# A change to a kernel

A Trainium2 kernel in raw Bass. Each change is traced through the code before it is run; then its result is given, and at the end why.

## The inputs

From the reference program:

~~~python
D_MODEL = 1024
BATCH = 1
SEQ = 512
DEPTH = 2
HEAD_DIM = 64
N_HEADS_A = D_MODEL // HEAD_DIM
WIDTH_A = N_HEADS_A * HEAD_DIM
N_Q_HEADS_B = D_MODEL // HEAD_DIM
N_KV_HEADS_B = 4
GROUP_B = N_Q_HEADS_B // N_KV_HEADS_B
WIDTH_B = N_Q_HEADS_B * HEAD_DIM
KV_WIDTH_B = N_KV_HEADS_B * HEAD_DIM
WINDOW = 128
Q_BLOCK = 128
ROT_DIM = HEAD_DIM // 4
ROPE_THETA = 500000.0
EPS = 1e-6
N_A_LAYERS = DEPTH // 2
N_B_LAYERS = DEPTH - N_A_LAYERS
DEPTH_2 = 1
D_MIX = D_MODEL
HG_HEADS = 4
HG_DK = 128
HG_DV = 128
HG_WIDTH = HG_HEADS * HG_DV
HG_CHUNK = 64
SA_HEADS = 4
SA_HEAD_DIM = 64
SA_WIDTH = SA_HEADS * SA_HEAD_DIM
IDX_HEADS = 8
IDX_DIM = 32
IDX_TOPK_MAX = 256
IDX_TOPK_DIV = 4
CV_WIDTH = D_MIX - HG_WIDTH - SA_WIDTH
CV_WIDTH_FILTER = 31
D_FF = 4 * D_MODEL
N_MOD = 6
NEG_BIG = -1e30
TINY = 1e-30
D_IN = sum(IN_SIZES)
_drawn_inputs = setup_inputs
def setup_inputs(seed=0):
    out = dict(first_inputs(seed))
    for name, value in second_inputs(seed + 1).items():
        if name != "x":
            out[name + "_2"] = value
    return out
def setup_inputs(seed=0):
    import zlib
    import numpy as np
    out = dict(_drawn_inputs(seed))
    spreads = {}
    factors = {'norm_a_g': 7.429,
     'b_forget': 4.405,
     'qnorm_a_g': 8.0,
     'knorm_a_g': 8.0,
     'kv_norm_g': 8.0,
     'knorm_b_g': 8.0,
     'norm_b_g': 8.0,
     'qnorm_b_g': 8.0,
     'sinks': 64.0,
     'norm_mix_w_2': 31.368,
     'hg_onorm_w_2': 64.0,
     'cv_b_2': 200.0,
     'cv_ln_w_2': 200.0,
     'cv_ln_b_2': 200.0,
     'ada_b_2': 7.212,
     'norm_mlp_w_2': 8.0,
     'cv_w_2': 12.502,
     'mlp_w1_2': 7.846,
     'mlp_w2_2': 7.245}
    for name, (base, spread) in spreads.items():
        noise = np.random.default_rng([zlib.crc32(name.encode()), seed]).standard_normal(out[name].shape)
        drawn = base * np.exp(spread * noise) if base else spread * noise
        out[name] = __import__('jax').numpy.asarray(drawn.astype(out[name].dtype))
    for name, factor in factors.items():
        out[name] = (out[name] * factor).astype(out[name].dtype)
    return out
~~~

## The kernel

This version passes the check below. Parts that the changes do not touch are left out, as marked.

~~~python
import math
import numpy as np
import concourse.bass as bass
from concourse import mybir
from contextlib import ExitStack
D = 1024
SEQ = 512
P = 128
KT = D // P
NQ = SEQ // P
DH = 64
WIDTH_A = 1024
EPS = 1e-6
SLOTS = 4
AHEAD = 3
# ... lines 16 to 20 left out
VEC = {}
# ... lines 22 to 25 left out
N_VEC = _at
# ... lines 27 to 37 left out
class Unit:
    def __init__(self, base, j=0, i=0, per=0):
        self.n = i * per + (base + j)
        self.slot = (base + j) % SLOTS
        self.of_slot = i * (per // SLOTS) + (base + j) // SLOTS
        self.of_pair = i * (per // 2) + (base + j) // 2
        self.bank = (base + j) % 2
        self.of_bank = i * (per // 2) + (base + j) // 2
def wait(eng, sem, value):
    if not isinstance(value, int) or value > 0:
        eng.wait_ge(sem, value)
# ... lines 49 to 67 left out
        self.eng, self.sem, self.base, self.here, self.i, self.per = eng, sem, 0, 0, 0, 0
# ... lines 69 to 73 left out
def repeated(eng, turns, body, link=None, first=0):
    start = link.here if link else 0
    body(first)
    if turns - first > 1:
        if link:
            per = link.here - start
            link.base += link.here - per
            link.here = 0
            link.per = per
            link.base -= per * first
            with eng.Fori(first + 1, turns) as i:
                link.i = i
                body(i)
                assert link.here == per or per == 0, (link.here, per)
            link.base += per * (turns - 1) + per
            link.here = 0
            link.i = link.per = 0
        else:
            with eng.Fori(first + 1, turns) as i:
                body(i)
def build(nc, a, out):
# ... lines 95 to 97 left out
    with ctx:
        def sb(name, shape, dt=f32):
            return ctx.enter_context(nc.sbuf_tensor(name, shape, dt))
        sems = {}
        def sem(name):
            counter, base = AFTER.get(name, (name, 0))
            if counter not in sems:
                sems[counter] = ctx.enter_context(nc.semaphore(counter))
            return sems[counter]
        def since(name):
            return AFTER.get(name, (name, 0))[1]
        def mark(name, count):
            return sem(name), count + since(name)
# ... lines 111 to 113 left out
        w32 = sb("w32", [P, 2, KT, P])
        wH, wL = sb("wH", [P, SLOTS, KT, P], f32r), sb("wL", [P, SLOTS, KT, P], f32r)
        adaw = sb("adaw", [P, 2, KT, P])
# ... lines 117 to 119 left out
        causal = band[:, 1, :]
        ones = sb("ones", [P, P])
# ... lines 122 to 128 stand in the diff
        sinkb = sb("sinkb", [P, 16])
        cs = sb("cs", [P, 2, SEQ])
# ... lines 131 to 140 left out
        qraw, kraw, vraw = sb("qraw", [P, SEQ]), sb("kraw", [P, SEQ]), sb("vraw", [P, SEQ])
# ... lines 142 to 151 left out
        vb = sb("vb", [P, 4, NQ, DH])
        kg, vg = kn, vp[:, :, 0:DH]
        c_dram = nc.dram_tensor("c_dram", [16, SEQ], f32).ap()
# ... lines 155 to 168 stand in the diff
        svp = vb[:, :, :, :].rearrange("p a b c -> p (a b c)").rearrange("p (q d) -> p q d", q=NQ)
        ca, cb, cth2 = [rms[:, 1, :], rinv[:, 1, :]], tmp, sq
# ... lines 171 to 187 left out
        S = [ctx.enter_context(nc.psum_tensor(f"S{n}", [P, SEQ], f32)) for n in range(2)]
        T = [ctx.enter_context(nc.psum_tensor(f"T{n}", [P, SEQ], f32)) for n in range(2)]
        O = ctx.enter_context(nc.psum_tensor("O", [P, SEQ], f32))
        N = ctx.enter_context(nc.psum_tensor("N", [P, SEQ], f32))
        w_here = [sem(f"w_here{n}") for n in range(2)]
        w_hi, w_lo, gemm_done = sem("w_hi"), sem("w_lo"), sem("gemm_done")
        UA, UOA, UKV, UB, UOB, UI, UH, UOM, UM = 1, 33, 41, 45, 61, 69, 82, 98, 106
        NU = UM + 4 * 16
        def cols(w, c):
            return w[0, :, bass.ds(c, P)].rearrange("(k p) n -> p k n", p=P)
        block = ctx.enter_context(nc.Block())
        A_AT = [0, P, 3 * P, 6 * P]
# ... lines 200 to 203 left out
        def _(sp):
            sp.dma_start(xin, a["x"][0].rearrange("(q p) d -> p q d", p=P)).then_inc(sem("x_here"), 16)
            for name, rows in VEC_ROWS:
                t = a[name]
                flat = t.rearrange("(r p) -> r p", p=P) if len(t.shape) == 1 else t.rearrange("a (r p) -> (a r) p", p=P)
                sp.dma_start(vecs[VEC[name]:VEC[name] + rows, :], flat).then_inc(sem("vec_here"), 16)
            for n, name in enumerate(["qnorm_a_g", "knorm_a_g", "qnorm_b_g", "knorm_b_g"]):
                t = a[name]
                col = t.rearrange("(p o) -> p o", o=1) if len(t.shape) == 1 else t.rearrange("o p -> p o")
                for half in range(2):
                    sp.dma_start(gains[half * DH:(half + 1) * DH, n:n + 1], col).then_inc(sem("vec_here"), 16)
            sp.dma_start(bfg[:, :], a["b_forget"].rearrange("o p -> p o")).then_inc(sem("vec_here"), 16)
            sp.dma_start(taps[:, :], a["cv_w_2"].rearrange("o t (c p) -> (o t c) p", p=P)).then_inc(sem("vec_here"), 16)
            sp.dma_start(sinkb[:, :], a["sinks"][0:1, :].partition_broadcast(P)).then_inc(sem("vec_here"), 16)
            sp.dma_start(posi[:, :], a["positions"].rearrange("(a s) -> a s", a=1).partition_broadcast(P)
                         ).then_inc(sem("pos_here"), 16)
# ... lines 220 to 244 stand in the diff
            def group_b(g):
# ... lines 246 to 259 stand in the diff
            def head(t):
                for j, c in enumerate((1, 0, 2, 3)):
                    load_unit(Unit(UH, j, t, 4), cols(wi, t * P + 512 * c))
            for t in range(4):
                head(t)
            for n in range(8):
                load_unit(Unit(UOM, n), cols(a["w_out_2"], n * P))
# ... lines 267 to 273 left out
            sp.wait_ge(sem("o_stored"), 16 * NQ)
        @block.gpsimd
        def _(pool):
            g = nc.gpsimd
            link = Link(pool, sem("pool_link"))
            g.memset(ones[:, :], 1.0).then_inc(sem("const"), 1)
# ... lines 280 to 300 left out
            def split_lo(u):
                pool.wait_ge(w_hi, u.n + 1)
                wait(pool, gemm_done, u.n - (SLOTS - 1))
                g.tensor_tensor(wL[:, u.slot], w32[:, u.slot % 2], wH[:, u.slot].bitcast(f32),
                                ALU.subtract).then_inc(w_lo, 1)
            def split_next(u):
                if u.n + AHEAD < NU:
                    split_lo(Unit(u.n + AHEAD))
# ... lines 309 to 340 stand in the diff
            link(g.iota(jj, pattern=[[0, P]], base=0, channel_multiplier=1),
# ... lines 342 to 371 left out
            def differences(t, steps):
                for step in steps:
# ... lines 374 to 380 left out
                    wait(pool, sem("h_x"), (t * 9 + (step - 1 if step > 1 else 0)) + since("h_x"))
                    if step == 1:
                        pool.wait_ge(sem("h_diff"), t * 9 + 1 + since("h_diff"))
                        whole = lambda x: x.rearrange("p (c k) -> p c k", c=4)
                        g.tensor_tensor(whole(dd[:, 1, :]), whole(gf)[:, :, P - 1:P].broadcast_to((P, 4, P)), whole(gf),
                                        ALU.subtract).then_inc(sem("h_diff"), 1)
# ... lines 387 to 394 left out
                    else:
                        g.tensor_tensor(d[:, :, 1, :], c[:, :, 1, :], mid, ALU.subtract).then_inc(sem("h_diff"), 1)
# ... lines 397 to 416 left out
        mm = nc.tensor.matmul
        v, s = nc.vector, nc.scalar
        def rsqrt_scalar(link, which, scale, taken, done):
            link(s.activation(rinv[:, which, :], N[:, :], ACT.Ln, bias=epsc[:, 0:1], scale=scale))
            s.activation(rms[:, which, :], N[:, :], ACT.Identity, bias=epsc[:, 0:1], scale=scale).then_inc(taken, 1)
# ... lines 422 to 431 left out
        def square(act, key, k, x_ready, before=0):
# ... lines 433 to 494 left out
        FIRST, SECOND = range(KT // 2), range(KT // 2, KT)
# ... lines 496 to 517 left out
        def take_logits(dve, ph, t, h, bias, blocks=range(NQ)):
            for q in blocks:
                w = (q + 1) * P
                dve.wait_ge(sem(f"{ph}_scores"), t * 8 + (4 * h + q + 1) + since(f"{ph}_scores"))
                if q == 0:
                    wait(dve, sem(f"{ph}_exps"), t * 8 + 4 * h + since(f"{ph}_exps"))
                v.memset(stat[:, h, 0, q:q + 1], 0.0)
                v.tensor_tensor_reduce(out=logits[:, A_AT[q]:A_AT[q] + w], in0=S[q % 2][:, 0:w], in1=bias(h, q),
                                       scale=-1.0, scalar=HUGE, op0=ALU.add, op1=ALU.min,
                                       accum_out=stat[:, h, 1, q:q + 1]).then_inc(sem(f"{ph}_logits"), 1)
# ... lines 528 to 535 left out
        def normalise(dve, link, ph, t, h):
            for q in range(NQ):
                w = (q + 1) * P
                dve.wait_ge(sem(f"{ph}_exps"), t * 8 + (4 * h + q + 1) + since(f"{ph}_exps"))
                link(v.reciprocal(stat[:, h, 3, q:q + 1], stat[:, h, 2, q:q + 1]))
                v.tensor_scalar(probs[:, A_AT[q]:A_AT[q] + w], probs[:, A_AT[q]:A_AT[q] + w],
                                stat[:, h, 3, q:q + 1], None, ALU.mult).then_inc(sem(f"{ph}_probs"), 1)
# ... lines 543 to 552 left out
        def take_turned(dve, ph, t, h):
            for kt in range(NQ):
                dve.wait_ge(sem(f"{ph}_pT"), t * 8 + (4 * h + kt + 1) + since(f"{ph}_pT"))
                if kt == 0:
                    wait(dve, sem(f"{ph}_o"), t * 2 + h + since(f"{ph}_o"))
                v.tensor_copy(probsT[:, AT_AT[kt]:AT_AT[kt] + SEQ - kt * P], T[kt % 2][:, 0:SEQ - kt * P]
                              ).then_inc(sem(f"{ph}_pT_out"), 1)
# ... lines 560 to 567 left out
        def raw_scalar(act, ph, n, which, u, dst, used):
            act.wait_ge(gemm_done, u.n + 1)
            if used is not None:
                wait(act, *used)
            s.activation(sq[:, which, :], G[u.bank][:, :], ACT.Square).then_inc(sem(f"{ph}_sq{which}"), 1)
            s.activation(dst[:, :], G[u.bank][:, :], ACT.Copy).then_inc(sem(f"{ph}_raw{which}"), 1)
        def sum_tensor(pe, ph, n, which, n_free):
# ... lines 575 to 577 left out
            mm(N[:, :], pair1[:, :], sq[:, which, :], start=True, stop=True).then_inc(sem(f"{ph}_sum{which}"), 1)
# ... lines 579 to 581 left out
        def normed_vector(dve, link, ph, n, which, src, dst, gain, used, done):
# ... lines 583 to 586 left out
            v.scalar_tensor_tensor(out=dst, in0=src[:, :], scalar=gains[:, gain:gain + 1], in1=rinv[:, which, :],
                                   op0=ALU.mult, op1=ALU.mult).then_inc(done, 1)
        def gate_vector(dve, ph, t, z, th, o_ready):
# ... lines 590 to 592 left out
            v.tensor_tensor(og[:, :], O[:, :], sg[:, :], ALU.mult).then_inc(sem(f"{ph}_gated"), 1)
# ... lines 594 to 597 left out
        def gated_high(act, ph, t, H):
            act.wait_ge(sem(f"{ph}_gated"), t + 1 + since(f"{ph}_gated"))
            s.activation(H[:, bass.ds(t, 1), :], og[:, :].unsqueeze(1), ACT.Copy).then_inc(sem(f"{ph}_gated_hi"), 1)
        def gated_low(dve, ph, t, H, L):
            dve.wait_ge(sem(f"{ph}_gated_hi"), t + 1 + since(f"{ph}_gated_hi"))
            v.tensor_tensor(L[:, bass.ds(t, 1), :], og[:, :].unsqueeze(1), H[:, bass.ds(t, 1), :].bitcast(f32),
                            ALU.subtract).then_inc(sem(f"{ph}_gated_lo"), 1)
        def add_output(dve, ph, unit, gate=None, key=None):
            for n in range(KT):
                u = unit(n)
                dve.wait_ge(gemm_done, u.n + 1)
                if gate is None:
                    v.tensor_tensor(xT[:, n, :], G[u.bank][:, :], xT[:, n, :], ALU.add).then_inc(sem(f"x_{ph}"), 1)
                else:
                    v.scalar_tensor_tensor(out=xT[:, n, :], in0=G[u.bank][:, :], scalar=modT[:, gate + n:gate + n + 1],
                                           in1=xT[:, n, :], op0=ALU.mult, op1=ALU.add).then_inc(sem(f"x_{ph}"), 1)
                if key and n:
# ... lines 615 to 627 stand in the diff
                pe.wait_ge(sem("b_q"), t + 1)
            wait(pe, sem("b_exps"), t * 8 + 4 * h)
            for q in range(NQ):
                at = [0, P, 0, 2 * P][q]
                w, k0 = B_W[q], max(q - 1, 0) * P
                mm(S[q // 2][:, at:at + w], qn[lo:hi, q * P:(q + 1) * P], kg[lo:hi, k0:k0 + w], start=True, stop=False)
# ... lines 634 to 644 left out
        def exps_b(act, t, h, head):
            act.wait_ge(sem("b_negmax"), t * 2 + (h + 1))
            wait(act, sem("b_pT"), t * 4 + 2 * h)
            for q in range(NQ):
                at = [0, P, 0, 2 * P][q]
# ... lines 650 to 670 left out
        def take_turned_b(dve, t, h):
            for n, w in ((0, 4), (1, 3)):
# ... lines 673 to 675 left out
                v.tensor_copy(probsT[:, n * 512:n * 512 + w * P], T[n][:, 0:w * P]).then_inc(sem("b_pT_out"), 1)
        def mix_b(pe, t, h):
            if h == 0:
                wait(pe, sem("b_gated"), t)
# ... lines 680 to 686 left out
        def _(pe):
# ... lines 688 to 697 left out
            nc.tensor.transpose(O[:, 192:254], taps[:, :], ident[0:62, 0:62]).then_inc(sem("vec_turned"), 1)
# ... lines 699 to 708 left out
            def pair_a(t, attend=True):
                def half(j, part, free):
                    gemm(pe, Unit(UA, j, t, 4), hi1, lo1, free, part=part)
                def attention(step, *args, **blocks):
                    if attend:
                        step(pe, "a", t - 1, *args, **blocks)
# ... lines 715 to 727 stand in the diff
                half(2, SECOND, None)
                if attend:
                    mix_values(pe, "a", t - 1, 0, v_a, mark("a_gated", t - 1))
                sum_tensor(pe, "a", t, 0, mark("a_sum1_taken", t))
                half(3, FIRST, mark("a_raw1", t + 1))
                attention(turn_probs, 1, blocks=(0, 1))
                sum_tensor(pe, "a", t, 1, mark("a_sum0_taken", t + 1))
                half(3, SECOND, None)
# ... lines 736 to 742 stand in the diff
            scores(pe, "a", 7, 0, True)
            scores(pe, "a", 7, 1, True)
            for h in range(2):
                turn_probs(pe, "a", 7, h)
                mix_values(pe, "a", 7, h, v_a, mark("a_gated", 7))
            for n in range(8):
# ... lines 749 to 755 stand in the diff
                     mark("lo_kv", 0) if n == 0 else None)
                if n in (1, 2):
                    sum_tensor(pe, "bk", 0, n - 1, mark("bk_sum0_taken", 1) if n == 2 else None)
                if n in (2, 3):
                    pe.wait_ge(sem("bk_normed"), n - 1)
                    pe.wait_ge(sem("bk_sum1_taken" if n == 2 else "bk_turn_taken"), 1)
                    mm(N[:, :], turnm[:, :], tmp[:, n - 2, :], start=True, stop=True).then_inc(sem("bk_turned"), 1)
# ... lines 763 to 769 left out
            def pair_b(t, attend, first):
                u0, u1, n = t["u"][0], t["u"][1], t["n"]
                free0 = mark("bv_raw", 1) if first else mark("b_raw0", n)
                free1 = mark("bv_raw", 2) if first else mark("b_zraw", n)
                gemm(pe, u0, hi2, lo2, free0, mark("lo_b", 0) if first else None, part=FIRST)
# ... lines 775 to 788 stand in the diff
                mm(N[:, :], turnm[:, :], qraw[:, :], start=True, stop=True).then_inc(sem("b_turned"), 1)
                if attend:
                    turn_b(pe, n - 1, 1)
                    mix_b(pe, n - 1, 1)
            def group_b(g):
                static = isinstance(g, int)
                pair_b(dict(n=g * 2, u=(Unit(UB, 0, g, 4), Unit(UB, 1, g, 4)), gprev=g), not (static and g == 0), static and g == 0)
                pair_b(dict(n=g * 2 + 1, u=(Unit(UB, 2, g, 4), Unit(UB, 3, g, 4)), gprev=g + 1), True, False)
# ... lines 797 to 803 left out
            turn_b(pe, 7, 1)
            mix_b(pe, 7, 1)
# ... lines 806 to 813 stand in the diff
                     mark("lo_mix", 0) if n == 0 else None)
            gemm(pe, Unit(UI, 3), hi2, lo2, mark("i_raw", 2))
            pe.wait_ge(sem("i_raw"), 3)
            for q in range(NQ):
                last = nc.tensor.transpose(T[0][:, q * P:(q + 1) * P], vraw[:, q * P:(q + 1) * P], ident[:, :])
# ... lines 819 to 879 left out
            def sum_h(t):
# ... lines 881 to 884 left out
                mm(N[:, :], ones[:, :], sq[:, 0, :], start=True, stop=True).then_inc(sem("h_sum"), 1)
# ... lines 886 to 973 left out
        def _(act):
            link = Link(act, sem("act_link"))
            s.preload_act_table_set("natural_log_exp_and_others")
            def split_hi(u):
                act.wait_ge(w_here[u.slot % 2], u.of_pair * 16 + 16)
                wait(act, gemm_done, u.n - (SLOTS - 1))
                s.activation(wH[:, u.slot], w32[:, u.slot % 2], ACT.Copy).then_inc(w_hi, 1)
# ... lines 981 to 993 left out
            cond = vecT[:, VEC["c_2"]:VEC["c_2"] + KT]
            silu_scalar_1(act, link, "c", 0, cond, cth[:, :])
            silu_scalar_2(act, "c", 0, cth[:, :])
            act.wait_ge(gemm_done, 1)
# ... lines 998 to 1004 left out
            def load_c(t):
# ... lines 1006 to 1008 left out
                act.dma_start(cbias[:, :, :], c_dram[bass.ds(t * 2, 2), :].partition_broadcast(P)
                              ).then_inc(sem("c_here"), 16)
            def pair_a(t, attend=True):
                split_hi(Unit(UA + AHEAD, 0, t, 4))
                if attend:
# ... lines 1014 to 1019 stand in the diff
                if attend:
                    exps(act, "a", t - 1, 1)
                load_c(t)
                act.wait_ge(gemm_done, u.n + 1)
                wait(act, sem("a_vturn"), t)
                s.activation(vraw[:, :], G[u.bank][:, :], ACT.Copy).then_inc(sem("a_vraw"), 1)
# ... lines 1026 to 1029 left out
                act.wait_ge(gemm_done, u.n + 1)
                wait(act, sem("a_silu"), t)
                s.activation(zraw[:, :], G[u.bank][:, :], ACT.Copy).then_inc(sem("a_zraw"), 1)
# ... lines 1033 to 1042 left out
            repeated(act, 8, pair_a, link, first=1)
            exps(act, "a", 7, 0)
            exps(act, "a", 7, 1)
            gated_high(act, "a", 7, hi2)
# ... lines 1047 to 1052 stand in the diff
            norm_high(act, "kv")
            split_next(Unit(UKV, 0))
# ... lines 1055 to 1062 left out
            for n in range(2):
                u = Unit(UKV, 2 + n)
                act.wait_ge(gemm_done, u.n + 1)
                s.activation([vraw, zraw][n][:, :], G[u.bank][:, :], ACT.Copy).then_inc(sem("bv_raw"), 1)
# ... lines 1067 to 1076 left out
            def pair_b(n, u0, u1, ahead, attend):
                split_hi(ahead[0])
# ... lines 1079 to 1085 stand in the diff
                act.wait_ge(gemm_done, u1.n + 1)
                wait(act, sem("b_silu"), n)
                s.activation(zraw[:, :], G[u1.bank][:, :], ACT.Copy).then_inc(sem("b_zraw"), 1)
                act.wait_ge(sem("b_zraw"), n + 1)
                silu_scalar_1(act, link, "b", n, zraw[:, :], th[:, :])
                if attend:
                    gated_high(act, "b", n - 1, hi1)
                silu_scalar_2(act, "b", n, th[:, :])
# ... lines 1094 to 1115 left out
            def raw(n):
                u = Unit(UI, n)
                act.wait_ge(gemm_done, u.n + 1)
                if n == 3:
                    act.wait_ge(sem("lo_mix"), KT + since("lo_mix"))
                s.activation(places[n][0], G[u.bank][:, :], ACT.Copy, scale=places[n][1]).then_inc(sem("i_raw"), 1)
# ... lines 1122 to 1159 left out
            def attend_c():
                for n in range(4):
                    exps(act, "c", *divmod(n, 2))
                    terms(CONV_CUTS[n + 10], CONV_CUTS[n + 11])
                    if n >= 2:
                        act.wait_ge(sem("c_gated"), n - 1 + since("c_gated"))
                        s.activation(hi1[:, 2 + n, :], og[:, :], ACT.Copy).then_inc(sem("c_gated_hi"), 1)
# ... lines 1167 to 1208 left out
            def raw_h(t, j, dst, used):
                u = Unit(UH, j, t, 4)
                act.wait_ge(gemm_done, u.n + 1)
                wait(act, sem(used), t + since(used))
                s.activation(dst[:, :], G[u.bank][:, :], ACT.Copy).then_inc(sem(f"h_raw{j}"), 1)
            def norm_head(t):
                act.wait_ge(sem("h_o"), t + 1 + since("h_o"))
                wait(act, sem("h_normed"), t)
                s.activation(sq[:, 0, :], O[:, :], ACT.Square).then_inc(sem("h_sq"), 1)
                act.wait_ge(sem("h_sum"), t + 1 + since("h_sum"))
                rsqrt_scalar(link, 0, 1.0 / P, sem("h_meansq"), sem("h_root"))
            def gated_h(t):
                act.wait_ge(sem("h_gated"), t + 1 + since("h_gated"))
                s.activation(hi1[:, bass.ds(t, 1), :], og[:, :].unsqueeze(1), ACT.Copy).then_inc(sem("h_gated_hi"), 1)
            def conv_norm():
# ... lines 1224 to 1234 left out
                for k in range(2):
                    act.wait_ge(sem("cv_gated"), k + 1)
                    s.activation(hi1[:, 6 + k, :], cth2[:, k, :], ACT.Copy).then_inc(sem("cv_gated_hi"), 1)
# ... lines 1238 to 1253 left out
            def quarter(c, ahead=True):
                for n in range(16):
                    if n < 8:
                        u = Unit(UM, n, c, 16)
                        act.wait_ge(gemm_done, u.n + 1)
                        wait(act, sem("f_sq"), c * 8 + (n - 1))
                        s.activation(tmp[:, n % 2, :], G[u.bank][:, :], ACT.Relu).then_inc(sem("f_relu"), 1)
# ... lines 1261 to 1264 left out
                    if 1 <= n < 9:
                        wait(act, sem("f_sq"), c * 8 + n)
                        s.activation(hi1[:, n - 1, :], rms[:, (n - 1) % 2, :], ACT.Copy).then_inc(sem("f_hi"), 1)
# ... lines 1268 to 1271 left out
            for q in range(NQ):
                for half in range(2):
                    act.wait_ge(sem("y_turned"), 2 * q + half + 1)
                    s.activation(xin[:, q, half * 512:half * 512 + 512], T[half][:, :], ACT.Copy
                                 ).then_inc(sem("y_out"), 1)
                act.wait_ge(sem("y_out"), 2 * q + 2)
                act.dma_start(out[0, q * P:(q + 1) * P, :], xin[:, q, :]).then_inc(sem("o_stored"), 16)
# ... lines 1279 to 1284 stand in the diff
                v.tensor_copy(xT[:, k, :], T[k % 2][:, :]).then_inc(sem("x_copied"), 1)
                if k:
                    add_square(dve, "a", k - 1)
            add_square(dve, "a", KT - 1)
            dve.wait_ge(sem("vec_turned"), 1)
            link(v.tensor_copy(vecT[:, :], O[:, 0:N_VEC]), v.tensor_copy(invf[:, :], O[:, 128:129]),
# ... lines 1291 to 1297 left out
            if True:
# ... lines 1299 to 1301 left out
                for dst, quarter in ((sinb, 0.0), (cosb, 0.25)):
                    link(v.tensor_scalar(num.bitcast(i32), ang, 1.0 / TWO_PI, quarter, ALU.mult, ALU.add))
                    link(v.tensor_copy(t0, num.bitcast(i32)))
                    for n, part in enumerate(TURN_PARTS):
                        link(v.scalar_tensor_tensor(out=(dst[:, :]), in0=t0, scalar=-part, in1=ang if n == 0 else dst[:, :],
                                                    op0=ALU.mult, op1=ALU.add))
                    link(v.tensor_scalar(dst[:, :], dst[:, :], quarter * TWO_PI, PI_DOWN, ALU.add, ALU.min))
# ... lines 1309 to 1315 stand in the diff
            v.tensor_tensor_scan(fz[:, 3, :], fz[:, 0, :], fz[:, 2, :], 0.0, ALU.mult, ALU.add
# ... lines 1317 to 1335 stand in the diff
                dve.wait_ge(sem("a_vturn"), t + 1)
                v.tensor_copy(vp[:, :, :], T[0][:, :].rearrange("p (q d) -> p q d", q=NQ)).then_inc(sem("a_v"), 1)
                silu_vector_1(dve, "a", t, zraw[:, :], th[:, :])
# ... lines 1339 to 1347 stand in the diff
            norm_vector(dve, link, "kv")
            dve.wait_ge(sem("lo_kv"), KT + since("lo_kv"))
            norm_vector(dve, link, "b")
            dve.wait_ge(sem("sines"), 2)
            def rotate(n, which, src, dst, ph, rot_ready, done):
# ... lines 1353 to 1355 left out
                v.tensor_tensor(dst, tmp2[:, 0, :], tmp2[:, 1, :], ALU.add).then_inc(done, 1)
            for n in range(2):
                normed_vector(dve, link, "bk", 0, n, [qraw, kraw][n], tmp[:, n, :], 3, mark("lo_b", KT), sem("bk_normed"))
# ... lines 1359 to 1361 left out
            for n in range(2):
                dve.wait_ge(sem("bv_turn"), n + 1)
                v.tensor_copy(vb[:, 2 * n:2 * n + 2, :, :].rearrange("p g q d -> p q g d"),
                              T[0][:, :].rearrange("p (q g d) -> p q g d", q=NQ, g=2)).then_inc(sem("bv_out"), 1)
            def load_group(g, scores_used, o_used):
                wait(dve, sem("b_scores"), scores_used)
                if isinstance(g, int) and g == 0:
                    dve.wait_ge(sem("kd_here"), 16 * 8)
                    dve.wait_ge(sem("bv_out"), 2)
# ... lines 1371 to 1377 stand in the diff
                    maxima_b(dve, link, n - 1, 1, n * 2 - 1)
                    take_turned_b(dve, n - 1, 0)
                dve.wait_ge(sem("b_root0"), n + 1)
                rsqrt_vector(link, 0)
                v.scalar_tensor_tensor(out=qraw[:, :], in0=qraw[:, :], scalar=gains[:, 2:3], in1=rinv[:, 0, :],
                                       op0=ALU.mult, op1=ALU.mult).then_inc(sem("b_normed"), 1)
                dve.wait_ge(sem("b_normed"), n + 1)
# ... lines 1385 to 1390 stand in the diff
                    take_turned_b(dve, n - 1, 1)
                silu_vector_1(dve, "b", n, zraw[:, :], th[:, :])
                if attend:
                    gate_vector(dve, "b", n - 1, None, None, mark("b_o", 2 * n))
                    gated_low(dve, "b", n - 1, hi1, lo1)
                silu_vector_2(dve, "b", n, zraw[:, :], th[:, :], mark("b_gated", n))
                if g is not None:
# ... lines 1398 to 1405 stand in the diff
            normalise_b(dve, link, 7, 0)
# ... lines 1407 to 1413 left out
            dve.wait_ge(sem("ada_done"), 48)
# ... lines 1415 to 1434 left out
            def index_score(q, h):
                n, w = 8 * q - 8 + h, (q + 1) * P
                part = sel[:, A_AT[q]:A_AT[q] + w]
                dve.wait_ge(sem("i_relu"), n + 1)
                relu = [th, sg][n % 2][:, 0:w]
                if h == 0:
                    v.tensor_scalar(part, relu, iwp[:, q, h:h + 1], None, ALU.mult).then_inc(sem("i_acc"), 1)
                else:
                    wait(dve, sem("i_acc"), n)
                    v.scalar_tensor_tensor(out=part, in0=relu, scalar=iwp[:, q, h:h + 1], in1=part, op0=ALU.mult,
                                           op1=ALU.add).then_inc(sem("i_acc"), 1)
            for q in range(1, NQ):
                for h in range(8):
                    index_score(q, h)
                part = sel[:, A_AT[q]:A_AT[q] + (q + 1) * P]
# ... lines 1450 to 1465 left out
            for n in range(4):
# ... lines 1467 to 1472 left out
                if n % 2:
# ... lines 1474 to 1477 left out
                    v.tensor_copy(og[:, :], O[:, :]).then_inc(sem("c_gated"), 1)
                    dve.wait_ge(sem("c_gated_hi"), t + 1 + since("c_gated_hi"))
                    v.tensor_tensor(lo1[:, 4 + t, :], og[:, :], hi1[:, 4 + t, :].bitcast(f32), ALU.subtract).then_inc(sem("c_gated_lo"), 1)
            def conv_norm():
                dve.wait_ge(sem("conv_sum"), 1)
                for k in range(2):
                    v.scalar_tensor_tensor(out=cacc[:, k, :], in0=N[:, :], scalar=-1.0 / 256, in1=cacc[:, k, :],
                                           op0=ALU.mult, op1=ALU.add).then_inc(sem("conv_centred"), 1)
# ... lines 1486 to 1624 left out
~~~

## The check

Each version is built for the chip and then run in the instruction-level simulator with its race detector on. The run must end, and the outputs must be finite and agree with the reference within bounds. A version can fail by a data race, a semaphore race, a deadlock, NaN or inf, wrong values, a read of memory that it has not written, or a refusal by the build. The simulator fills memory that was never written with NaN and refuses most reads of bytes that still belong to an earlier tile.

## Change 1, to the kernel above

~~~diff
--- before.py
+++ after.py
@@ -122,7 +122,8 @@
         pair1 = sb("pair1", [P, P])
         turnm = sb("turnm", [P, P])
         epsc = sb("epsc", [P, 1])
-        vecs = sb("vecs", [N_VEC, P])
+        cin = sb("cin", [P, 2 * P])
+        vecs, taps = cin[0:N_VEC, 0:P], cin[0:62, P:2 * P]
         vecT = sb("vecT", [P, N_VEC])
         gains = sb("gains", [P, 4])
         bfg = sb("bfg", [16, 1])
@@ -155,14 +156,16 @@
         row = sb("row", [1, P])
         modT = sb("modT", [P, 48])
         gainm = sb("gainm", [P, 16])
-        cact, cth = sb("cact", [P, KT]), sb("cth", [P, KT])
-        taps = sb("taps", [62, P])
+        cth = sb("cth", [P, KT])
+        cact = cin[:, :].rearrange("p (k m) -> p k m", k=KT)
         tapT = sb("tapT", [P, 62])
         iqT = cs
         ik4 = qraw
         iwp = sb("iwp", [P, NQ, 8])
         best = sb("best", [P, 2, 8])
         flat = adaw[:, :, :, :].rearrange("p a k n -> p (a k n)")
+        adak = flat.rearrange("p (k n) -> p k n", k=KT)
+        ada_part = vb[:, 0:2, :, :].rearrange("p a b c -> p (a b c)")
         sel = flat[:, 0:1280]
         restart = flat[:, 1280:1792]
         sqT, skT, svT = cbias, kd[:, 0:2, :], kd[:, 2:4, :]
@@ -220,25 +223,23 @@
             def load_unit(u, src):
                 wait(sp, w_lo, u.n - 1)
                 sp.dma_start(w32[:, u.slot % 2], src).then_inc(w_here[u.slot % 2], 16)
-            def load_ada(e, slot):
-                wait(sp, sem("ada_done"), e - 1)
-                sp.dma_start(adaw[:, slot], cols(a["ada_w_2"], e * P)).then_inc(sem(f"ada_here{slot}"), 16)
-            def ada_two(e):
-                load_ada(e, 0)
-                load_ada(e + 1, 1)
+            def load_ada(step):
+                wait(sp, sem("ada_summed"), step)
+                sp.dma_start(adak, a["ada_w_2"][0, :, bass.ds(step * 256, 256)].rearrange("(k p) n -> p k n", p=P)
+                             ).then_inc(sem("ada_here"), 16)
             wa, wb = a["w_in_a"], a["w_in_b"]
             load_unit(Unit(0), cols(wa, 3 * WIDTH_A))
             def pair_a(t):
                 for j, c in enumerate([0, WIDTH_A, 2 * WIDTH_A, 3 * WIDTH_A + 16]):
                     load_unit(Unit(UA, j, t, 4), cols(wa, t * P + c))
-                    if j in (1, 3) and not (isinstance(t, int) and t == 0):
-                        ada_two(4 * t - (4 if j == 1 else 2))
+                    if j == 1 and not (isinstance(t, int) and t == 0):
+                        load_ada(t - 1)
             pair_a(0)
             repeated(sp, 8, pair_a, first=1)
             for n in range(8):
                 load_unit(Unit(UOA, n), cols(a["w_out_a"], n * P))
-                if n in (0, 3):
-                    ada_two(28 if n == 0 else 30)
+                if n == 2:
+                    load_ada(7)
             wkv = a["w_kv"].rearrange("(o k) n -> o k n", o=1)
             for n in range(4):
                 load_unit(Unit(UKV, n), cols(wkv, n * P))
@@ -246,14 +247,14 @@
                 for p in range(2):
                     for j, c in enumerate([0, D]):
                         load_unit(Unit(UB, 2 * p + j, g, 4), cols(wb, g * (2 * P) + (p * P + c)))
-                        if j == 0 and not (isinstance(g, int) and g == 0):
-                            ada_two(g * 4 + (28 + 2 * p))
+                        if j == 1 or p or not (isinstance(g, int) and g == 0):
+                            load_ada(g * 4 + (7 + 2 * p + j))
             group_b(0)
             repeated(sp, 4, group_b, first=1)
             for n in range(8):
                 load_unit(Unit(UOB, n), cols(a["w_out_b"], n * P))
-                if n in (0, 2):
-                    ada_two(44 + n)
+                if n == 0:
+                    load_ada(23)
             wi = a["w_in_2"]
             for n, c in enumerate(I_COLUMNS):
                 load_unit(Unit(UI, n), cols(wi, c))
@@ -309,32 +310,12 @@
             for n in range(AHEAD):
                 split_lo(Unit(n))
             split_next(Unit(0))
-            def fold_two(e, of_slot):
-                for slot in range(2):
-                    pool.wait_ge(sem(f"ada_here{slot}"), of_slot * 16 + 16)
-                    w = adaw[:, slot]
-                    link(g.tensor_tensor(w, w, cact[:, :].unsqueeze(2).broadcast_to((P, KT, P)), ALU.mult))
-                    link(g.tensor_tensor(w[:, 0:4, :], w[:, 0:4, :], w[:, 4:8, :], ALU.add))
-                    link(g.tensor_tensor(w[:, 0:2, :], w[:, 0:2, :], w[:, 2:4, :], ALU.add))
-                    g.tensor_tensor(w[:, 0, :], w[:, 0, :], w[:, 1, :], ALU.add).then_inc(sem("ada_folded"), 1)
-            def pair(t):
-                for j in range(4):
-                    split_lo(Unit(UA + AHEAD, j, t, 4))
-                    if j == 1 and isinstance(t, int) and t == 0:
-                        pool.wait_ge(sem("c_silu"), 1)
-                    if j % 2:
-                        fold_two(4 * t + (j - 1), 2 * t + j // 2)
-            repeated(pool, 8, pair, link)
+            pool.wait_ge(w_lo, UA + AHEAD + 32)
             for n in range(8):
                 split_next(Unit(UOA, n))
             for n in range(4):
                 split_next(Unit(UKV, n))
-            def group(t):
-                for j in range(4):
-                    split_lo(Unit(UB + AHEAD, j, t, 4))
-                    if j % 2:
-                        fold_two(4 * t + (32 + j - 1), 2 * t + (16 + j // 2))
-            repeated(pool, 4, group, link)
+            pool.wait_ge(w_lo, UB + AHEAD + 16)
             for n in range(8):
                 split_next(Unit(UOB, n))
             pool.wait_ge(sem("ada_done"), 48)
@@ -615,13 +596,23 @@
                     add_square(dve, key, n - 1)
             if key:
                 add_square(dve, key, KT - 1)
-        def ada(pe, e, slot):
-            pe.wait_ge(sem("ada_folded"), e + 1)
-            mm(T[1][:, bass.ds(384 + e, 1)], adaw[:, slot, 0, :], ones[:, 0:1], start=True, stop=True
-               ).then_inc(sem("ada_done"), 1)
-        def ada_two(pe, e):
-            for slot in range(2):
-                ada(pe, e + slot, slot)
+        def ada_sums(pe, step, bank, at):
+            pe.wait_ge(sem("ada_here"), step * 16 + 16)
+            for i in range(2):
+                for j in range(4):
+                    k = 2 * j + i
+                    last = mm(bank[32 * j:32 * j + 32, at:at + 256], cact[:, k, :], adak[:, k, :], start=(i == 0),
+                              stop=(i == 1))
+            last.then_inc(sem("ada_summed"), 1)
+        def ada_take(act, step, bank, at, part):
+            act.wait_ge(sem("ada_summed"), step + 1)
+            wait(act, sem("ada_done"), step * 2 - 2)
+            s.activation(part, bank[:, at:at + 256], ACT.Copy).then_inc(sem("ada_taken"), 1)
+        def ada_turn(pe, step, part):
+            pe.wait_ge(sem("ada_taken"), step + 1)
+            for b in range(2):
+                mm(T[1][:, bass.ds(384 + 2 * step + b, 1)], part[:, b * P:(b + 1) * P], ones[:, 0:1], start=True, stop=True
+                   ).then_inc(sem("ada_done"), 1)
         def scores_b(pe, t, h):
             lo, hi = h * DH, (h + 1) * DH
             if h == 0:
@@ -715,13 +706,17 @@
                 for part, blocks in ((FIRST, (0, 1)), (SECOND, (2, 3))):
                     half(0, part, mark("a_vraw", t))
                     attention(scores, 0, True, blocks=blocks)
+                    if attend and part is FIRST:
+                        pe.wait_ge(sem("c_silu"), 1)
+                        wait(pe, *mark("a_gated", t - 1))
+                        ada_sums(pe, t - 1, O, 0)
                 free = mark("a_zraw", t) if attend else mark("f_raw", 1)
                 half(1, FIRST, free)
                 attention(scores, 1, True, blocks=(0, 1))
                 half(1, SECOND, free)
                 attention(scores, 1, True, blocks=(2, 3))
                 if attend:
-                    ada_two(pe, 4 * t - 2)
+                    ada_turn(pe, t - 1, ada_part[:, 0:256])
                 attention(turn_probs, 0, blocks=(0, 1))
                 half(2, FIRST, mark("a_raw0", t + 1))
                 attention(turn_probs, 0, blocks=(2, 3))
@@ -736,7 +731,6 @@
                 attention(turn_probs, 1, blocks=(2, 3))
                 if attend:
                     mix_values(pe, "a", t - 1, 1, v_a, mark("a_gated", t - 1))
-                ada_two(pe, 4 * t)
                 turn_v(t)
             pair_a(0, False)
             repeated(pe, 8, pair_a, first=1)
@@ -749,7 +743,9 @@
                 gemm(pe, Unit(UOA, n), hi2, lo2, mark("x_a", n - 1) if n > 1 else [mark("a_vraw", 8), mark("a_zraw", 8)][n],
                      mark("a_gated_lo", 0) if n == 0 else None)
                 if n == 1:
-                    ada_two(pe, 30)
+                    ada_sums(pe, 7, T[0], 0)
+                if n == 3:
+                    ada_turn(pe, 7, ada_part[:, 0:256])
             norm_tensor(pe, "kv")
             for n in range(4):
                 gemm(pe, Unit(UKV, n), hi1, lo1, [mark("x_a", 7), mark("x_a", 8), mark("bk_raw0", 1), mark("bk_raw1", 1)][n],
@@ -775,14 +771,18 @@
                 if attend:
                     pe.wait_ge(sem("b_kg"), t["gprev"])
                     scores_b(pe, n - 1, 0)
+                wait(pe, sem("b_gated"), n - 1)
+                ada_sums(pe, 2 * n + 8, O, 0)
                 gemm(pe, u0, hi2, lo2, None, mark("lo_b", 0) if first else None, part=SECOND)
                 gemm(pe, u1, hi2, lo2, free1, part=FIRST)
+                ada_sums(pe, 2 * n + 9, O, 256)
                 sum_tensor(pe, "b", n, 0, mark("bk_turn_taken", 2) if first else mark("b_turn_taken", n))
                 if attend:
                     scores_b(pe, n - 1, 1)
-                    ada_two(pe, 30 + 2 * n)
                     turn_b(pe, n - 1, 0)
                 gemm(pe, u1, hi2, lo2, None, part=SECOND)
+                for i in range(2):
+                    ada_turn(pe, 2 * n + (8 + i), kraw[:, 256 * i:256 * i + 256])
                 if attend:
                     mix_b(pe, n - 1, 0)
                 pe.wait_ge(sem("b_normed"), n + 1)
@@ -806,8 +806,6 @@
             for n in range(8):
                 gemm(pe, Unit(UOB, n), hi1, lo1, mark("x_b", n - 1) if n > 1 else [mark("b_raw0", 8), mark("b_zraw", 8)][n],
                      mark("b_gated_lo", 0) if n == 0 else None)
-                if n == 2:
-                    ada_two(pe, 46)
             norm_tensor(pe, "mix")
             for n in range(3):
                 gemm(pe, Unit(UI, n), hi2, lo2, [mark("x_b", 7), mark("x_b", 8), mark("i_raw", 1)][n],
@@ -1014,6 +1012,8 @@
                     exps(act, "a", t - 1, 0)
                 raw_scalar(act, "a", t, 0, Unit(UA, 0, t, 4), qraw, mark("a_qk", t * 2))
                 split_hi(Unit(UA + AHEAD, 1, t, 4))
+                if attend:
+                    ada_take(act, t - 1, O, 0, ada_part[:, 0:256])
                 raw_scalar(act, "a", t, 1, Unit(UA, 1, t, 4), kraw, mark("a_qk", t * 2))
                 split_hi(Unit(UA + AHEAD, 2, t, 4))
                 u = Unit(UA, 2, t, 4)
@@ -1047,6 +1047,8 @@
             for n in range(9):
                 if n < 8:
                     split_next(Unit(UOA, n))
+                if n == 1:
+                    ada_take(act, 7, T[0], 0, ada_part[:, 0:256])
                 if n:
                     square(act, "kv", n - 1, sem("x_a"))
             norm_scalar(act, link, "kv")
@@ -1079,7 +1081,9 @@
                 if attend:
                     exps_b(act, n - 1, 0, n * 2 - 2)
                 raw_scalar(act, "b", n, 0, u0, qraw, mark("b_q", n))
+                ada_take(act, 2 * n + 8, O, 0, kraw[:, 0:256])
                 root_scalar(act, link, "b", n, 0)
+                ada_take(act, 2 * n + 9, O, 256, kraw[:, 256:512])
                 split_hi(ahead[1])
                 if attend:
                     exps_b(act, n - 1, 1, n * 2 - 1)
@@ -1279,6 +1283,11 @@
         @block.vector
         def _(dve):
             link = Link(dve, sem("dve_link"))
+            def split_lo(u):
+                dve.wait_ge(w_hi, u.n + 1)
+                wait(dve, gemm_done, u.n - (SLOTS - 1))
+                v.tensor_tensor(wL[:, u.slot], w32[:, u.slot % 2], wH[:, u.slot].bitcast(f32),
+                                ALU.subtract).then_inc(w_lo, 1)
             cond = vecT[:, VEC["c_2"]:VEC["c_2"] + KT]
             for k in range(KT):
                 dve.wait_ge(sem("x_turned"), k + 1)
@@ -1309,7 +1318,8 @@
                     link(v.tensor_scalar(dst[:, :], dst[:, :], -PI_DOWN, None, ALU.max))
             v.memset(stat[:, 0, 0, 0:1], 0.0).then_inc(sem("angles"), 1)
             dve.wait_ge(sem("c_sigmoid"), 1)
-            v.tensor_tensor(cact[:, :], cond, cth[:, :], ALU.mult).then_inc(sem("c_silu"), 1)
+            link(v.memset(cin[:, :], 0.0))
+            v.tensor_tensor(cact[:, :, 0], cond, cth[:, :], ALU.mult).then_inc(sem("c_silu"), 1)
             dve.wait_ge(sem("f_ln"), 1)
             link(v.tensor_scalar(fz[:, 1, :], fz[:, 0, :], 0.0, None, ALU.min))
             link(v.tensor_tensor(fz[:, 2, :], fz[:, 3, :], fz[:, 1, :], ALU.subtract), v.memset(fz[:, 0, :], 1.0))
@@ -1317,19 +1327,37 @@
                                  ).then_inc(sem("c_ready"), 1)
             def c_bias(h, q):
                 return cbias[:, h, 0:(q + 1) * P]
-            def attend_a(t):
+            def attend_a(t, ahead):
                 dve.wait_ge(sem("c_here"), t * 16 + 16)
                 take_logits(dve, "a", t, 0, c_bias)
                 take_logits(dve, "a", t, 1, c_bias, (0, 1))
                 normalise(dve, link, "a", t, 0)
+                split_lo(ahead)
                 take_logits(dve, "a", t, 1, c_bias, (2, 3))
                 take_turned(dve, "a", t, 0)
+            def attend_a_2(t):
                 normalise(dve, link, "a", t, 1)
                 take_turned(dve, "a", t, 1)
+            def take_last_a():
+                dve.wait_ge(sem("c_here"), 8 * 16)
+                take_logits(dve, "a", 7, 0, c_bias)
+                take_logits(dve, "a", 7, 1, c_bias, (0, 1))
+                normalise(dve, link, "a", 7, 0)
+                take_logits(dve, "a", 7, 1, c_bias, (2, 3))
+                take_turned(dve, "a", 7, 0)
+                attend_a_2(7)
             def pair_a(t, attend=True):
-                if attend:
-                    attend_a(t - 1)
+                ahead = [Unit(UA + AHEAD, j, t, 4) for j in range(4)]
+                split_lo(ahead[0])
+                if attend:
+                    attend_a(t - 1, ahead[1])
+                else:
+                    split_lo(ahead[1])
+                split_lo(ahead[2])
+                if attend:
+                    attend_a_2(t - 1)
                 normed_vector(dve, link, "a", t, 0, qraw, qn[:, :], 0, mark("a_scores", t * 8), sem("a_qk"))
+                split_lo(ahead[3])
                 normed_vector(dve, link, "a", t, 1, kraw, kn[:, :], 1, mark("a_scores", t * 8), sem("a_qk"))
                 if attend:
                     gate_vector(dve, "a", t - 1, None, None, mark("a_o", 2 * t))
@@ -1339,9 +1367,10 @@
                 if attend:
                     gated_low(dve, "a", t - 1, hi2, lo2)
                 silu_vector_2(dve, "a", t, zraw[:, :], th[:, :], mark("a_gated", t))
+            dve.wait_ge(w_lo, UA + AHEAD)
             pair_a(0, False)
             repeated(dve, 8, pair_a, link, first=1)
-            attend_a(7)
+            take_last_a()
             gate_vector(dve, "a", 7, None, None, mark("a_o", 16))
             gated_low(dve, "a", 7, hi2, lo2)
             add_output(dve, "a", lambda n: Unit(UOA, n), key="kv")
@@ -1371,7 +1400,8 @@
                 v.tensor_copy(kg[:, :].unsqueeze(1), kd[:, bass.ds(g, 1), :])
                 wait(dve, sem("b_o"), o_used)
                 v.tensor_copy(vg.unsqueeze(1), vb[:, bass.ds(g, 1), :, :]).then_inc(sem("b_kg"), 1)
-            def pair_b(n, attend, g=None):
+            def pair_b(n, attend, ahead, g=None):
+                split_lo(ahead[0])
                 if attend:
                     maxima_b(dve, link, n - 1, 0, n * 2 - 2)
                     normalise_b(dve, link, n - 1, 0)
@@ -1385,6 +1415,7 @@
                 link(v.tensor_tensor(tmp2[:, 1, :], qraw[:, :], cosb[:, :], ALU.mult))
                 if attend:
                     normalise_b(dve, link, n - 1, 1)
+                split_lo(ahead[1])
                 wait(dve, sem("b_scores"), n * 2)
                 rotate(n, 0, qraw[:, :], qn[:, :], "b", mark("b_turned", n + 1), sem("b_q"))
                 if attend:
@@ -1398,8 +1429,9 @@
                     load_group(g, n * 2, n * 2)
             def group_b(g):
                 first = isinstance(g, int) and g == 0
-                pair_b(g * 2, not first, g)
-                pair_b(g * 2 + 1, True)
+                pair_b(g * 2, not first, [Unit(UB + AHEAD, j, g, 4) for j in (0, 1)], g)
+                pair_b(g * 2 + 1, True, [Unit(UB + AHEAD, j, g, 4) for j in (2, 3)])
+            dve.wait_ge(w_lo, UB + AHEAD)
             group_b(0)
             repeated(dve, 4, group_b, link, first=1)
             maxima_b(dve, link, 7, 0, 14)
~~~

### Trace

1. Hunks in order.
 - Allocation: `vecs` and `taps` become views of `cin` [P,256]. `cact` views `cin` as [P,8,32], `adak` views `adaw` as [P,8,256], and `ada_part` views `vb[:, 0:2]`.
 - SP: one `load_ada(step)` moves 256 columns, gated by `ada_summed`.
 - Pool: the folds and the splits of units 4..35 and 48..63 go, replaced by two `w_lo` waits.
 - PE: `ada_sums` writes O or T[0], and `ada_turn` writes T[1] columns 384 up.
 - ACT: `ada_take` copies into `ada_part` or `kraw`.
 - DVE: takes over `split_lo` in pair_a and pair_b, and adds the memset of `cin`.

2. Arithmetic. `ada_sums` puts k=2j and 2j+1 in partitions 32j..32j+31. Only column 0 of each `cact[:, k, :]` is nonzero, so row 32j holds the partial sum and the other rows hold zero. The `ones` product in `ada_turn` adds the four rows, giving column 384+2·step+b. Steps 0..23 give 48 columns. K=128, M=32 and N=256 are legal sizes, and the output starts 0/32/64/96 are column tiles. Four groups are open at once in one bank, each in its own quadrant; the Trainium skill's PSUM page says such groups are independent. Values hold.

3. Does the memset of `cin` overtake readers of `vecs` or `taps`? The taps transpose carries the `vec_turned` increment, and DVE waits for it long before `link(v.memset(cin[:, :], 0.0))`. Matmuls finish in program order, so earlier PE transposes are covered too. The write of `cact[:, :, 0]` follows the linked memset, and PE waits `c_silu` before step 0. Closed.

4. Split counts. Pool splits 0,1,2 and then 3, so `w_lo`=4, and DVE waits UA+AHEAD=4. DVE splits 4+4t+j up to 35, reaching 36; Pool waits 1+3+32=36. Pool then splits 36..47, reaching 48=UB+AHEAD. DVE splits 48..63, reaching 64=45+3+16. The two incrementing engines alternate behind these waits, so no wait on `w_lo` can be met by the wrong engine.

5. Deadlock in phase a, pair t. `ahead[0]`=4t+4 needs `gemm_done`≥4t+1, met by the previous pair. `ahead[1]`=4t+5 needs unit (t,0), which PE finishes before the second head's first scores. Its load needs `w_lo`≥4t+4, reached by the previous `ahead[3]`. `load_ada(t-1)` needs `ada_summed`≥t-1, met in pair t-1. At t=1 that is 0. At the end, `load_ada(7)` needs 7, met by pair 7. No cycle.

6. Deadlock in phase b. Step 2n+8 is loaded after unit 46+2n and step 2n+9 after unit 47+2n; unit 48+2n comes behind the latter, so it needs PE's sums of step 2n+8. Those need u0's first half, old scores and `b_gated`≥n-1, all supplied by pair n-1. At n=0, Pool needs unit 47, loaded before `load_ada(9)`. Unit 49 waits for sums 9, which need no DVE work of pair 0. At n=7, steps 22 and 23 match the loads 12+10 and the one after UOB 0. It runs through.

7. Is `ada_part` overwritten early? `wait(act, sem("ada_done"), step * 2 - 2)` covers only step-2. However, `ada_summed`≥step+1 comes from a PE matmul after the previous `ada_turn`, and PE completes in order. In phase b the two halves of `kraw` alternate, and 4n+14 is exactly the count after step 2n+6. Before step 8, PE has waited `bk_normed`≥2, so the normalising read of `kraw` is over. The destination of the bk rotation is in left-out lines.

8. O in phase a. `a_gated`≥t-1 frees it, ACT copies it, and `ada_turn` waits for `ada_taken` before `mix_values` writes O. Bank-clean. Step 7 uses T[0] in UOA, idle by then, and `ada_turn` at n=3 waits for the copy.

9. O in phase b. PE issues `ada_sums(pe, 2 * n + 8, O, 0)`, two gemm halves, then `ada_sums(pe, 2 * n + 9, O, 256)`. ACT meanwhile runs `ada_take(act, 2 * n + 8, O, 0, kraw[:, 0:256])`. Does anything order that read before PE's second write? The second `ada_sums` waits only `ada_here`; its load waits `ada_summed`≥2n+9, raised by PE itself. `free1` is `b_zraw` n, an earlier pair's. No edge comes from `ada_taken`. The columns are disjoint, but all four quadrants of one 2 KiB bank are written while ACT may read it. The PSUM page makes TensorE write against ScalarE read on one bank and quadrant a collision even at disjoint columns. At n=0 ACT must also do `raw_scalar` first, so the copy can be late.

10. T[1] in phase b. The old `ada_two` stood before `turn_b(pe, n - 1, 0)`. Now `ada_turn` stands after it, before `mix_b(pe, n - 1, 0)`. DVE's `take_turned_b(dve, n - 1, 0)` reads `T[n][:, 0:w * P]`, for T[1] columns 0..383. `ada_turn` waits `ada_taken`≥2n+10; ACT gets there through `root_scalar`, whose sum PE makes before `turn_b`. Neither passes through DVE's `b_pT_out`. So PE writes T[1] column 400 up beside a DVE read of the same bank: a second unordered pair, from n=1 on.

11. Remaining places. `sel` and `restart` overlay `adaw`, and their phase waits `ada_done`≥48, after all sums. `mix_b` writes O only after both copies, through `ada_turn`. `vb` is rewritten only after step 7 was turned.

12. Weighing. Counts, values and progress all close. Two same-bank pairs remain open; the O pair arises first, in pair 0 of phase b, and the T[1] pair from pair 1. Their bytes are disjoint, so a check by bytes alone, or one that needs actual overlap in time, would let them through; that keeps a pass quite possible. The expected failure is a PSUM bank conflict between PE and ACT on O.

Verdict before the run: it fails with a data race (chance of passing: 47 in 100).

### Result

The version failed with a data race.

~~~text
PsumBankConflict: PSUM bank conflict (core 0): Activation READ(O) and the earlier PE WRITE(O) both use PSUM bank 6, partitions 0-31, and nothing orders them: the earlier instruction is PE instruction #1658 and engine Activation is only synchronized with PE instructions through #1641.
Prior Instruction I-2476 :  PE Matmult out=[dt.float32@O_set+256:[[512, 32], [1, 256]]] in=[dt.float32@adaw_set+256:[[2048, 128], [1, 256]], dt.float32@cin_set+32:[[256, 128], [1, 32]]] start_tensor_calc=False stop_tensor_calc=True tile_size=(128, 32) tile_position=(0, 0) 
Current Instruction I-7182 : ACT Activation wait:S[ada_done]>=14 out=[dt.float32@kraw_set:[[512, 128], [1, 256]]] in=[dt.float32@O_set:[[512, 128], [1, 256]], 0, 1, 0] func=ActivationFunctionType.Copy  update:S[ada_taken]++1
Prior Instruction Traceback:
  File 
~~~

## Trying a fix

Step 9 found this: PE #1658 is the second `ada_sums`, writing `O` at 256, unordered against the ACT copy to `kraw` that waits `ada_done`>=14, step 8. PE must wait for that copy. Step 10's T[1] pair is the same slip and needs `b_pT_out`.

~~~diff
--- before.py
+++ after.py
@@ -776,4 +776,5 @@
                 gemm(pe, u0, hi2, lo2, None, mark("lo_b", 0) if first else None, part=SECOND)
                 gemm(pe, u1, hi2, lo2, free1, part=FIRST)
+                pe.wait_ge(sem("ada_taken"), 2 * n + 9)
                 ada_sums(pe, 2 * n + 9, O, 256)
                 sum_tensor(pe, "b", n, 0, mark("bk_turn_taken", 2) if first else mark("b_turn_taken", n))
@@ -782,4 +783,6 @@
                     turn_b(pe, n - 1, 0)
                 gemm(pe, u1, hi2, lo2, None, part=SECOND)
+                if attend:
+                    pe.wait_ge(*mark("b_pT_out", 4 * n - 2))
                 for i in range(2):
                     ada_turn(pe, 2 * n + (8 + i), kraw[:, 256 * i:256 * i + 256])
~~~

The count 2n+9 covers the copy of step 2n+8; ACT reaches it with u0 and the old scores, all issued earlier by PE. The count 4n-2 covers both T reads of head 0 of pair n-1, which follow scores and turns already issued. Neither wait should close a cycle. The remaining risk is a hidden fault, likely around `kraw` and the left-out bk rotation and its DMAs. Chance of passing: 69 in 100.

The patched version passed the check.

The run confirms that the two waits together are accepted and cause no deadlock; the patched version was not run on a chip. The `ada_taken` wait cures the conflict on `O` with real order, and gives up the overlap of PE's second sums with ACT's copy of the first. No run tested the `b_pT_out` wait alone or reported a conflict on T[1], so that hunk is not proven. The forecast's doubt about `kraw` guessed at left-out lines and did not show.

## Why change 1 failed

The rule is order by bank and partitions, not by bytes, and comes from the message. The Trainium skill's PSUM page agrees: a TensorE write and a ScalarE read in one bank and quadrant collide even at disjoint columns. Before the change the printed phase-b lines gave ACT no read of `O`, and the ada products went to T[1]. On a chip the failing version can raise `PSUM_COLLISION` and corrupt the copy whenever the two overlap (not run).

The trace in hindsight. The forecast was right. Step 9 decided it, naming engines and bank as the message does; step 12 named pair 0.

Two details are wrong; neither changes a finding. Step 9: "`free1` is `b_zraw` n"; in pair 0 it is `mark("bv_raw", 2)`, still earlier than the copy. Step 10: "`ada_turn` waits `ada_taken`≥2n+10" holds for the second turn only; the first waits for 2n+9, which ACT raises before `root_scalar`.

Step 10's T[1] pair was not reached by the failing run. The patched version orders it with its wait on `b_pT_out`, so its pass does not show whether the check would have reported it. Step 3's "earlier PE transposes" rests partly on left-out lines.

The result settles step 12's doubt about bytes: disjoint bytes do not excuse an unordered pair of two engines in one PSUM bank and quadrant.

To carry over. When a change puts two results in different columns of one PSUM bank, check that each engine's read of the first is ordered against the write of the second, by bank and quadrant. Copy after both writes, make the second write wait for the first copy, or put the second result in another bank that is free.
